# A change to a kernel

A Trainium2 kernel in Tile. Each change is traced through the code before it is run; then its result is given, and at the end why.

## The inputs

From the reference program:

~~~python
D_MODEL = 2048
BATCH = 1
SEQ = 256
DEPTH = 2
CHUNK = 64
N_A_LAYERS = DEPTH // 2
N_B_LAYERS = DEPTH - N_A_LAYERS
RWKV_HEAD = 64
RWKV_HEADS = D_MODEL // RWKV_HEAD
DECAY_LORA = 96
AAA_LORA = 96
MV_LORA = 64
GATE_LORA = 256
N_MIX = 6
LNX_EPS = 1e-5 * RWKV_HEAD
FOX_HEAD = 128
FOX_HEADS = D_MODEL // FOX_HEAD
Q_BLOCK = 128
D_FF = 4 * D_MODEL
RMS_EPS = 1e-6
kernel_name = "rwkv7_fox_yoco_hybrid"
_drawn_inputs = setup_inputs
def setup_inputs(seed: int = 0) -> dict:
    key = jax.random.key(seed)
    ks = iter(jax.random.split(key, 40))
    D = D_MODEL
    nrm = lambda shape, scale: jax.random.normal(next(ks), shape, jnp.float32) * scale
    unif = lambda shape, lo, hi: jax.random.uniform(next(ks), shape, jnp.float32, lo, hi)
    na, nb = N_A_LAYERS, N_B_LAYERS
    return {
        "x": nrm((BATCH, SEQ, D), 1.0),
        "mix_norm": 1.0 + nrm((DEPTH, D), 0.02),
        "ffn_norm": 1.0 + nrm((DEPTH, D), 0.02),
        "final_norm": 1.0 + nrm((D,), 0.02),
        "rwkv_x_mix": unif((na, N_MIX, D), 0.0, 1.0),
        "rwkv_w_rkv": nrm((na, 3, D, D), D ** -0.5),
        "rwkv_w0": unif((na, D), -6.0, -1.0),
        "rwkv_w1": nrm((na, D, DECAY_LORA), D ** -0.5),
        "rwkv_w2": nrm((na, DECAY_LORA, D), 0.5 * DECAY_LORA ** -0.5),
        "rwkv_a0": nrm((na, D), 0.1),
        "rwkv_a1": nrm((na, D, AAA_LORA), D ** -0.5),
        "rwkv_a2": nrm((na, AAA_LORA, D), AAA_LORA ** -0.5),
        "rwkv_v0": nrm((na - 1, D), 0.1),
        "rwkv_v1": nrm((na - 1, D, MV_LORA), D ** -0.5),
        "rwkv_v2": nrm((na - 1, MV_LORA, D), MV_LORA ** -0.5),
        "rwkv_g1": nrm((na, D, GATE_LORA), D ** -0.5),
        "rwkv_g2": nrm((na, GATE_LORA, D), GATE_LORA ** -0.5),
        "rwkv_k_k": 0.85 + nrm((na, D), 0.02),
        "rwkv_k_a": 1.0 + nrm((na, D), 0.02),
        "rwkv_r_k": nrm((na, RWKV_HEADS, RWKV_HEAD), 0.1),
        "rwkv_lnx_w": 1.0 + nrm((na, D), 0.02),
        "rwkv_lnx_b": nrm((na, D), 0.02),
        "rwkv_w_o": nrm((na, D, D), D ** -0.5),
        "kv_norm": 1.0 + nrm((D,), 0.02),
        "w_kvf": nrm((D, 2 * D + FOX_HEADS), D ** -0.5),
        "b_f": nrm((FOX_HEADS,), 0.1),
        "fox_w_q": nrm((nb, D, D), D ** -0.5),
        "fox_w_o": nrm((nb, D, D), D ** -0.5),
        "mlp_w_up": nrm((DEPTH, D, D_FF), D ** -0.5),
        "mlp_w_down": nrm((DEPTH, D_FF, D), D_FF ** -0.5),
    }
def setup_inputs(seed=0):
    import zlib
    import numpy as np
    out = dict(_drawn_inputs(seed))
    spreads = {}
    factors = {'final_norm': 25.468,
     'rwkv_w1': 4.344,
     'rwkv_w2': 4.286,
     'rwkv_k_k': 17.761,
     'rwkv_k_a': 4.313,
     'rwkv_lnx_w': 5.174,
     'rwkv_lnx_b': 4.873,
     'kv_norm': 16.942,
     'b_f': 2.721,
     'ffn_norm': 2.735}
    for name, (base, spread) in spreads.items():
        noise = np.random.default_rng([zlib.crc32(name.encode()), seed]).standard_normal(out[name].shape)
        drawn = base * np.exp(spread * noise) if base else spread * noise
        out[name] = __import__('jax').numpy.asarray(drawn.astype(out[name].dtype))
    for name, factor in factors.items():
        out[name] = (out[name] * factor).astype(out[name].dtype)
    return out
~~~

## The kernel

This version passes the check below. Parts that the changes do not touch are left out, as marked.

~~~python
import math
from collections import deque
from contextlib import ExitStack
import numpy as np
import concourse.bass as bass
import concourse.tile as tile
from concourse import mybir
from concourse._compat import with_exitstack
F32 = mybir.dt.float32
F32R = mybir.dt.float32r
F16 = mybir.dt.float16
AF = mybir.ActivationFunctionType
ALU = mybir.AluOpType
PSUM = bass.MemoryType.PSUM
DRAM = bass.MemoryType.DRAM
P = 128
T = 256
D = 2048
KT = D // P
FF = 4 * D
CH = 64
NCH = T // CH
NPAIR = D // P
HEADS = 16
LN_EPS = 1e-5 * 64
RMS_EPS = 1e-6
CDEC = math.exp(-0.5)
NEG = -1.0e30
WK, WSP = 2, 4
VEC = ["mix0", "mix1", "ffn0", "ffn1", "fin", "kvn", "xm0", "xm1", "xm2", "xm3", "xm4", "xm5",
       "w0", "a0", "kk", "ka", "rk", "lnw", "lnb"]
VIX = {n: i for i, n in enumerate(VEC)}
C32 = {"ident": 128, "mle": 64, "mlt": 64, "nmlt": 64, "onesbd": 128, "scan": 256, "causal": 128}
C16 = {"ib0t": 64, "ids": 64, "ib0": 64, "ib1": 64, "ib2": 64, "ib3": 64, "ib4": 64, "ib5": 64}
def _offsets(d):
    o, r = 0, {}
    for k, n in d.items():
        r[k] = (o, n)
        o += n
    return r, o
C32_OFF, C32_N = _offsets(C32)
C16_OFF, C16_N = _offsets(C16)
def shape_constants():
# ... lines 44 to 52 left out
    c["scan"] = np.tile((np.arange(T) % CH != 0)[None, :], (P, 1))
    c["causal"] = np.where(p[None, :] <= p[:, None], 0.0, NEG)
    a32 = np.concatenate([np.asarray(c[k], np.float32) for k in C32], axis=1)
    e = {}
    for s in range(6):
        b = 1 << s
        m = half & (q[:, None] // (2 * b) == q[None, :] // (2 * b)) & (q[:, None] // b % 2 == 1) \
            & (q[None, :] // b % 2 == 0)
        f = np.eye(P) - m
        e[f"ib{s}"] = np.concatenate([f[0:CH, 0:CH], f[CH:P, CH:P]], axis=0)
        if s == 0:
            e["ib0t"] = np.concatenate([f[0:CH, 0:CH].T, f[CH:P, CH:P].T], axis=0)
    e["ids"] = np.concatenate([np.eye(CH), np.eye(CH)], axis=0)
    a16 = np.concatenate([np.asarray(e[k], np.float16) for k in C16], axis=1)
    return np.ascontiguousarray(a32), np.ascontiguousarray(a16)
ENG = {
    "kssh": "S", "kssl": "V", "ev0": "S", "ev1": "V", "mixl": "V", "kkn": "V", "wcc": "S", "kka": "V", "bka": "V",
    "bkb": "V", "bh": "S", "chh": "V", "cl": "V", "yi": "V", "yc": "S", "xc": "S", "ra": "G", "dg": "G", "bt": "S",
    "kt": "S", "yn": "V", "sw": "G", "zt": "V", "ua": "S", "ub": "S", "yt": "V", "ctr": "V", "ygt": "V", "rk": "G",
}
MIX = {
    "h": (1, 0), "k": (4, 4), "r": (2, 2), "v": (3, 3), "w": (1, 1), "a": (1, 1), "g": (3, 3),
}
G4 = range(4)
STREAMS_A = (["first", "ln", "h", "mk"] + [f"gk{g}" for g in G4] + ["la", "lw", "lg", "gate"] + [f"prep{u}" for u in range(8)]
             + ["mr"] + [f"gr{g}" for g in G4] + ["mv"] + [f"gv{g}" for g in G4] + [f"inv{u}" for u in range(8)])
STREAMS_B = [f"rec{u}" for u in range(8)] + ["wo2", "wo3", "wo0", "wo1", "xl0", "xl1"] + [f"wt{g}" for g in G4]
ORDER_A = STREAMS_A
ORDER_B = STREAMS_B
class Tape:
    def __init__(self):
        self.ops = None
    def record(self, gen):
        self.ops, self.step = [], 0
        for _ in gen:
            self.step += 1
        ops, self.ops = self.ops, None
        return ops
class Tap:
    def __init__(self, tape, eng, letter):
        self._t, self._e, self._l = tape, eng, letter
    def __getattr__(self, name):
        f = getattr(self._e, name)
        def call(*a, **k):
            if self._t.ops is None:
                return f(*a, **k)
            self._t.ops.append((self._l, self._t.step, f, a, k))
        return call
def emit(stream, op):
    return op[2](*op[3], **op[4])
@with_exitstack
def trunk_kernel(ctx: ExitStack, tc: tile.TileContext, xin, vecs, bfv, c32, c16, w_rkv, w1, w2, a1, a2, g1, g2,
# ... lines 105 to 108 left out
    PE, S, V, G, Q = (Tap(tape, e, n) for e, n in ((nc.tensor, "P"), (nc.scalar, "S"), (nc.vector, "V"),
                                                   (nc.gpsimd, "G"), (nc.sync, "Q")))
    mm = PE.matmul
    act = S.activation
    dma = ldma = sdma = Q.dma_start
    cpool = ctx.enter_context(tc.tile_pool(name="const", bufs=1))
    wraw = ctx.enter_context(tc.tile_pool(name="wraw", bufs=4))
    wsp = ctx.enter_context(tc.tile_pool(name="wsp", bufs=5))
    big = ctx.enter_context(tc.tile_pool(name="big", bufs=1))
    psm = ctx.enter_context(tc.tile_pool(name="psm", bufs=4, space=PSUM))
    pss = ctx.enter_context(tc.tile_pool(name="pss", bufs=4, space=PSUM))
    dpool = ctx.enter_context(tc.tile_pool(name="scratch", bufs=1, space=DRAM))
    opA = big.tile([P, KT, 2, T], F32R, name="opA")
    opB = big.tile([P, KT, 2, T], F32R, name="opB")
    opAH, opAL, opBH, opBL = opA[:, :, 0, :], opA[:, :, 1, :], opB[:, :, 0, :], opB[:, :, 1, :]
    xT = big.tile([P, KT, T], F32, name="xT")
    xsrc = xin.rearrange("(k p) t -> p k t", p=P)
    XG = ((0, 4), (4, 8), (8, 12), (12, 16))
    for k0, k1 in XG:
        dma(xT[:, k0:k1, :], xsrc[:, k0:k1, :])
    vec = cpool.tile([P, len(VEC) * KT], F32, name="vec")
    dma(vec, vecs)
    k32 = cpool.tile([P, C32_N], F32, name="k32")
    dma(k32, c32)
    k16 = cpool.tile([P, C16_N], F16, name="k16")
    dma(k16, c16)
    bf = cpool.tile([HEADS, 1], F32, name="bf")
    dma(bf, bfv)
    ones = cpool.tile([P, P], F32, name="ones")
    G.memset(ones, 1.0)
    eps_r = cpool.tile([P, 1], F32, name="eps_r")
    G.memset(eps_r, RMS_EPS)
    eps_l = cpool.tile([P, 1], F32, name="eps_l")
    G.memset(eps_l, LN_EPS)
    negv = cpool.tile([P, 2 * KT], F32, name="negv")
    def C(n):
        o, m = (C32_OFF[n] if n in C32_OFF else C16_OFF[n])
        return (k32 if n in C32_OFF else k16)[:, o:o + m]
    def vcol(n, k):
        i = VIX[n] * KT + k
        return vec[:, i:i + 1]
    V.tensor_scalar(negv[:, 0:KT], vec[:, VIX["w0"] * KT:VIX["w0"] * KT + KT], -1.0, None, op0=ALU.mult)
    V.tensor_scalar(negv[:, KT:2 * KT], vec[:, VIX["a0"] * KT:VIX["a0"] * KT + KT], -1.0, None, op0=ALU.mult)
    def cp(n, o, i):
        if ENG[n] == "S":
            S.copy(o, i)
        else:
            (V if ENG[n] == "V" else G).tensor_copy(o, i)
    def tt(n, o, a, b, op):
        (V if ENG[n] == "V" else G).tensor_tensor(o, a, b, op=op)
    def side(name):
        return pss.tile([P, 512], F32, tag="side", name=name)
    def bcast(ap, n):
        return ap[:, None, :].to_broadcast([ap.shape[0], n, ap.shape[1]])
    def load_split(src, p, nk, n, per=1, wraw=wraw, wsp=wsp):
        raw = wraw.tile([p, nk, n], F32, tag="wr", name="wr")
        if callable(src):
            src(raw)
        else:
            dma(raw, src)
        hl = []
        for k in range(0, nk, per):
            h = wsp.tile([p, per, n], F32R, tag="wh", name="wh")
            S.copy(h, raw[:, k:k + per, :])
            lo = wsp.tile([p, per, n], F32R, tag="wl", name="wl")
            V.tensor_tensor(lo, raw[:, k:k + per, :], h.bitcast(F32), op=ALU.subtract)
            hl += [(h[:, i, :], lo[:, i, :]) for i in range(per)]
        return hl
    def mm3(ps, wh, wl, xh, xl, first, last, bank_first=True):
        mm(ps, wh, xh, start=first and bank_first, stop=False, skip_group_check=True)
        mm(ps, wh, xl, start=False, stop=False, skip_group_check=True)
        mm(ps, wl, xh, start=False, stop=last, skip_group_check=True)
    def by_pair(w, k0, col):
        def load(raw):
            for q in range(2):
                dma(raw[q * CH:(q + 1) * CH], w[(k0 + q) * P:(k0 + q + 1) * P, col:col + 512]
                    .rearrange("(h v) n -> v h n", h=2))
        return load
    def gemm_steps(w, col, xh, xl, evac, ks=None, ps=None, ready=None, pairs=False):
        ks = list(range(KT)) if ks is None else list(ks)
        if ps is None:
            ps = []
        fresh = not ps
        if fresh:
            ps += [psm.tile([P, 2, T], F32, tag="mm", name="mm") for _ in range(2)]
        for k0 in ks[::2]:
            hl = load_split(by_pair(w, k0, col) if pairs else
                            w[k0 * P:(k0 + 2) * P, col:col + 512].rearrange("(k p) n -> p k n", p=P), P, 2, 512)
            for kk in range(2):
                k = k0 + kk
                assert ready is None or ready(k)
                h, lo = hl[kk]
                for m in range(4):
                    mm3(ps[m // 2][:, m % 2, :], h[:, m * P:(m + 1) * P], lo[:, m * P:(m + 1) * P],
                        xh[:, k, :], xl[:, k, :], k == ks[0] and fresh, k == KT - 1, m % 2 == 0)
                yield
        if evac is not None:
            for b in range(2):
                evac(b, ps[b])
    wide = {"n": 1}
    def wide_sums(w, col, x, wpools, per=2):
        wide["n"] += 1
        ps = [(psm if wide["n"] % 2 else pss).tile([P, 512], F32, tag="mm" if wide["n"] % 2 else "side", name="mmw")
              for _ in range(4)]
        for k0 in range(0, KT, WK):
            hl = load_split(w[k0 * P:(k0 + WK) * P, col:col + 512].rearrange("(k p) n -> p k n", p=P), P, WK, 512, per,
                            *wpools)
            for k1 in range(0, WK, 2):
                ks = [(k0 + k1 + i, *hl[k1 + i]) for i in range(2)]
                for k, h, _ in ks:
                    for m in range(4):
                        mm(ps[m], h[:, m * P:(m + 1) * P], x[:, k].rearrange("p h t -> p (h t)"), start=k == 0,
                           stop=False, skip_group_check=True)
                for k, _, lo in ks:
                    for m in range(4):
                        mm(ps[m][:, 0:T], lo[:, m * P:(m + 1) * P], x[:, k, 0, :], start=False, stop=k == KT - 1,
                           skip_group_check=True)
        return ps
    def narrow_steps(w, col, x, evac, ks=None, ps=None):
        ks = list(range(KT)) if ks is None else list(ks)
        ps = [] if ps is None else ps
        if not ps:
            ps += [psm.tile([P, 512], F32, tag="mm", name="mmn") for _ in range(2)]
        for k0 in ks[::4]:
            hl = load_split(w[k0 * P:(k0 + 4) * P, col:col + 256].rearrange("(k p) n -> p k n", p=P), P, 4, 256, 2)
            for i in range(4):
                for m in range(2):
                    mm(ps[m], hl[i][0][:, m * P:(m + 1) * P], x[:, k0 + i].rearrange("p h t -> p (h t)"),
                       start=k0 + i == 0, stop=False, skip_group_check=True)
            for i in range(4):
                for m in range(2):
                    mm(ps[m][:, 0:T], hl[i][1][:, m * P:(m + 1) * P], x[:, k0 + i, 0, :], start=False,
                       stop=k0 + i == KT - 1, skip_group_check=True)
            yield
        if evac is not None:
            evac(ps)
    def gemm_wide(w, col, x, name, pool, wpools, evac):
        ps = wide_sums(w, col, x, wpools)
        for b in range(2):
            t = pool.tile([P, 2, T], F32, tag=name, name=name, bufs=3)
            for j in range(2):
                S.copy(t[:, j, :], ps[2 * b + j][:, T:2 * T])
                V.tensor_tensor(t[:, j, :], ps[2 * b + j][:, 0:T], t[:, j, :], op=ALU.add)
            evac(b, t)
    def gemm_group(*args, **kw):
        for _ in gemm_steps(*args, **kw):
            pass
    all_ops = {}
    def record(names):
        for n in names:
            all_ops[n] = tape.record(streams[n])
            continue
            last = None
            for op in []:
                if op[0] != "P" or op[:2] != last:
                    rec.setdefault(n + op[0], deque()).append([])
                rec[n + op[0]][-1].append(op)
                last = op[:2]
    last = {}
    def replay(order):
        for n in order:
            for op in all_ops[n]:
                last[op[0]] = emit(n, op)
    def merge(*parts):
        live = [[g, n, 0] for g, n in parts]
        while live:
            s = min(live, key=lambda e: e[2] / e[1])
            try:
                next(s[0])
                s[2] += 1
            except StopIteration:
                live.remove(s)
    def chain(*gens):
        for g in gens:
            yield from g
    class Norm:
        def __init__(self, pool, name):
            self.pool, self.name = pool, name
            self.acc = pool.tile([P, 2, T], F32, tag="nacc", name="nacc")
            self.first, self.tail = True, []
        def add(self, kp, last=False):
            xs = xT[:, 2 * kp:2 * kp + 2, :]
            if last:
                self.tail.append(self.pool.tile([P, 2, T], F32, tag="nsq", name="nsq"))
                if len(self.tail) == 1:
                    act(self.tail[-1], xs, AF.Square)
                else:
                    V.tensor_tensor(self.tail[-1], xs, xs, op=ALU.mult)
            elif self.first:
                act(self.acc, xs, AF.Square)
                self.first = False
            else:
                sq = self.pool.tile([P, 2, T], F32, tag="nsq", name="nsq")
                act(sq, xs, AF.Square)
                G.tensor_tensor(self.acc, self.acc, sq, op=ALU.add)
        def ln(self):
            ps = side("nps")[:, 0:T]
            parts = [self.acc[:, 0, :], self.acc[:, 1, :]]
            parts += [t[:, j, :] for t in self.tail for j in range(2)]
            for j, t in enumerate(parts):
                mm(ps, ones, t, start=j == 0, stop=j == len(parts) - 1)
            self.l = self.pool.tile([P, T], F32, tag="nln", name="nln")
            act(self.l, ps, AF.Ln, bias=eps_r, scale=1.0 / D)
        def power(self, e, tag, scale=None):
            r = self.pool.tile([P, T], F32, tag=tag, name=tag)
            act(r, self.l, AF.Exp, scale=e)
            if scale is not None:
                V.tensor_scalar(r, r, scale, None, op0=ALU.mult)
            return r
    def operand(gain, kp, oh, ol):
        for k in (2 * kp, 2 * kp + 1):
            act(oh[:, k, :], xT[:, k, :], AF.Copy, scale=vcol(gain, k))
            V.scalar_tensor_tensor(ol[:, k, :], xT[:, k, :], vcol(gain, k), oh[:, k, :].bitcast(F32),
                                   op0=ALU.mult, op1=ALU.subtract)
    def split(src, oh, ol, gp=False):
        S.copy(oh, src)
        (G if gp else V).tensor_tensor(ol, src, oh.bitcast(F32), op=ALU.subtract)
    def mlp(layer, norm, pool, wpools, a, b, final):
        wide["n"] = 1
        y = pool.tile([P, 2, D], F32, tag="y", name="y", bufs=1)
        late = []
        def down_group(c, g):
            pool_, tag = ((pss, "side"), (psm, "mm"))[g // 2]
            ps = [pool_.tile([P, 512], F32, tag=tag, name="mmd") for _ in range(2)]
# ... lines 333 to 352 left out
        def finish(g):
            for j in range(2):
                kp = 2 * g + j
                tp = side("ytp").rearrange("p (k t) -> p k t", k=2)
                for kk in range(2):
                    for i in range(2):
                        n = (2 * kp + kk) * P
                        PE.transpose(tp[:, kk, i * P:(i + 1) * P], y[:, i, n:n + P], C("ident"))
                xs = xT[:, 2 * kp:2 * kp + 2, :]
                V.tensor_tensor(xs, tp, xs, op=ALU.add)
                final(kp)
        for c in range(FF // D):
            for g in range(4):
                def up_evac(i, t, g=g):
                    act(t, t, AF.Relu)
                    s = pool.tile([P, 2, T], F32, tag="ms", name="ms", bufs=3)
                    G.tensor_tensor(s, t, t, op=ALU.mult)
                    k = 4 * g + 2 * i
                    split(s, b[:, k:k + 2, 0, :], b[:, k:k + 2, 1, :])
                gemm_wide(w_up[layer], c * D + g * 512, a, "mt", pool, wpools, up_evac)
                if c == 0 and g == 1:
                    norm.ln()
                    r2 = norm.power(-1.0, "nr2")
                if c == 0 and g == 3:
# ... lines 377 to 379 left out
                    rc = pool.tile([P, 2], F32, tag="rc", name="rc", bufs=1)
# ... lines 381 to 386 left out
    HA, HB = H = slice(0, 64), slice(64, 128)
    OWN, SWAP = 0, 1
    U = NPAIR // 2
    def scratch(name, w=2 * T):
        return dpool.tile([U, P, w], F32, name=name)
    s_r, s_g, s_k2, s_e3, s_at, s_b, s_k, s_y, s_zk, s_p = (
        scratch(f"s_{n}") for n in ("r", "g", "k2", "e3", "at", "b", "k", "y", "zk", "p"))
    s_v = scratch("v")
    WC = cpool.tile([P, NPAIR, NCH], F32, name="WC")
    def fl(t):
        return t.rearrange("p a b -> p (a b)") if len(t.shape) == 3 else t.rearrange("p a b c -> p (a b c)")
    def c3(t):
        return t.rearrange("p (c t) -> p c t", c=NCH)
    def c8(t):
        if len(t.shape) == 3:
            return t.rearrange("p q (c t) -> p (q c) t", c=NCH)
        return t.rearrange("p q c t -> p (q c) t")
    evpool = ctx.enter_context(tc.tile_pool(name="evac", bufs=2))
    def evac_copy(t, b, ps):
        cp(f"ev{b}", t, ps)
    def spill_evac(dst, g):
        def ev(b, ps):
            t = evpool.tile([P, 2, T], F32, tag="ev", name="ev")
            evac_copy(t, b, ps)
            sdma(dst[2 * g + b], fl(t))
        return ev
    ipctx, ppctx = ExitStack(), ExitStack()
    ip = ipctx.enter_context(tc.tile_pool(name="inv", bufs=1, reuse_waits="tile"))
    pp = ppctx.enter_context(tc.tile_pool(name="proj", bufs=1, reuse_waits="tile"))
    hT = pp.tile([P, KT, T + 1], F32, name="hT")
    dT = xT
    lnp = cpool.tile([P, 2, KT], F32, name="lnp")
    def ln_steps():
        assert VIX["lnb"] == VIX["lnw"] + 1
        cols = vec[:, VIX["lnw"] * KT:(VIX["lnb"] + 1) * KT].rearrange("p (w u q) -> p q w u", w=2, q=2)
        for h in range(2):
            ps = side(f"lnp{h}")[:, 0:KT].rearrange("p (w u) -> p w u", w=2)
            for q in range(2):
                mm(ps[H[q]], C("ident")[H[h], H[h]], cols[H[h], q], start=True, stop=True, skip_group_check=True)
            V.tensor_copy(lnp.rearrange("p w (u h) -> p h w u", h=2)[:, h], ps)
        yield
    gh = pp.tile([P, 2, T], F32, name="gh")
    rs = gh[:, 0, :]
    def first_steps():
# ... lines 431 to 434 left out
        ps = side("hps")[:, 0:T]
        for i, (k0, k1) in enumerate(XG):
# ... lines 437 to 446 left out
        act(rs, ps, AF.Ln, bias=eps_r, scale=1.0 / D)
        act(rs, rs, AF.Exp, scale=-0.5)
    mixed = {"h": 0, 0: 0, 1: 0, 2: 0}
    def on(n):
        return lambda k: k % MIX[n][0] < MIX[n][1]
    def h_d(k):
        V.scalar_tensor_tensor(hT[:, k, 1:], xT[:, k, :], vcol("mix0", k), rs, op0=ALU.mult, op1=ALU.mult)
        (V if on("h")(k) else G).tensor_tensor(dT[:, k, :], hT[:, k, 0:T], hT[:, k, 1:], op=ALU.subtract)
    def h_steps():
        for k in range(KT):
            h_d(k)
            mixed["h"] = k + 1
            yield
    def mix(n, k, fast):
        assert k < mixed["h"]
        xs = pp.tile([P, T], F32, tag="xs", name="xs", bufs=3)
        if fast:
            V.scalar_tensor_tensor(xs, dT[:, k, :], vcol(f"xm{n}", k), hT[:, k, 1:], op0=ALU.mult, op1=ALU.add)
        else:
            act(xs, dT[:, k, :], AF.Copy, scale=vcol(f"xm{n}", k))
            G.tensor_tensor(xs, xs, hT[:, k, 1:], op=ALU.add)
        return xs
    def mix_steps(n, oh, ol, fast):
        for k in range(KT):
            split(mix(n, k, fast(k)), oh[:, k, :], ol[:, k, :], ENG["mixl"] == "G")
            mixed[n] = k + 1
            yield
    def lora_in(n, w, rank, nk, fast, done):
        nm = (rank + P - 1) // P
        ps = side("lps").rearrange("p (m t) -> p m t", m=2)
        for k0 in range(0, KT, nk):
            raw = wraw.tile([P, nk, rank], F32, tag="wr", name="wr")
            dma(raw, w[k0 * P:(k0 + nk) * P, :].rearrange("(k p) n -> p k n", p=P))
            for kk in range(nk):
                k = k0 + kk
                xs = mix(n, k, fast(k))
                for m in range(nm):
                    c0, c1 = m * P, min(rank, (m + 1) * P)
                    mm(ps[0:c1 - c0, m, :], raw[:, kk, c0:c1], xs, start=k == 0 and m == 0, stop=k == KT - 1,
                       skip_group_check=True)
                yield
        done(ps)
    def sigmoid_tail(o, e):
        act(e, e, AF.Ln, bias=ones[0:e.shape[0], 0:1])
        act(o, e, AF.Exp, scale=-1.0)
    th = pp.tile([96, T], F32, name="th")
    ah = pp.tile([96, T], F32, name="ah")
    def w_done(ps):
        act(th, ps[0:96, 0, :], AF.Exp, scale=-2.0)
        sigmoid_tail(th, th)
        V.tensor_scalar(th, th, 2.0, -1.0, op0=ALU.mult, op1=ALU.add)
    def a_done(ps):
        S.copy(ah, ps[0:96, 0, :])
    def g_done(ps):
        act(gh, ps, AF.Exp, scale=-1.0)
        sigmoid_tail(gh, gh)
    def gate_steps():
        for g in range(4):
            raw = wraw.tile([P, 2, 512], F32, tag="wr", name="wr")
            dma(raw, g2[:, 512 * g:512 * g + 512].rearrange("(k p) n -> p k n", p=P))
            ev = spill_evac(s_g, g)
            for b in range(2):
                ps = psm.tile([P, 2, T], F32, tag="mm", name="mmg")
                for m in range(2):
                    c = (2 * b + m) * P
                    for kk in range(2):
                        mm(ps[:, m, :], raw[:, kk, c:c + P], gh[:, kk, :], start=kk == 0 and m == 0, stop=kk == 1,
                           skip_group_check=True)
                ev(b, ps)
                yield
    onesr = cpool.tile([P, P], F32R, name="onesr")
    V.tensor_copy(onesr, C("onesbd"))
    def head_sum(name, pool, x):
        h = pool.tile([P, 2 * T], F32R, tag="hsh", name="hsh", bufs=1)
        lo = pool.tile([P, 2 * T], F32R, tag="hsl", name="hsl", bufs=1)
        cp(name + "h", h, fl(x))
        tt(name + "l", lo, fl(x), h.bitcast(F32), ALU.subtract)
        ps = side(name)
        mm(ps, onesr, h, start=True, stop=False)
        mm(ps, onesr, lo, start=False, stop=True)
        return ps
    kraw = {}
    def k_evac(g):
        def ev(b, ps):
            t = pp.tile([P, 2, T], F32, tag="kr", name="kr", bufs=4)
            evac_copy(t, b, ps)
            kraw[2 * g + b] = t
        return ev
    wa = {}
    finished = set()
    def prep_steps(u):
        p0 = 2 * u
        if u % 2 == 0:
            g = u // 2
            for n, w in (("w", w2), ("a", a2)):
                wa[n] = pp.tile([96, 512], F32, tag=f"{n}2", name=f"{n}2", bufs=1)
                dma(wa[n], w[:, 512 * g:512 * g + 512])
        def tmp(tag, bufs=1):
            return pp.tile([P, 2, T], F32, tag=tag, name=tag, bufs=bufs)
        cs, a = tmp("cs"), tmp("ka")
        kr = kraw[u]
        kk, sq = tmp("kkk"), tmp("ksq")
        for q in range(2):
            act(kk[:, q, :], kr[:, q, :], AF.Copy, scale=vcol("kk", p0 + q))
        act(sq, kk, AF.Square)
        ss = head_sum("kss", pp, sq)
        V.tensor_scalar(fl(sq), ss, 1e-24, None, op0=ALU.max)
        yield
        for w, x, bias, dst in ((wa["w"], th, 0, cs), (wa["a"], ah, KT, a)):
            ps = side("lo2").rearrange("p (m t) -> p m t", m=2)
            for m in range(2):
                c = (2 * (u % 2) + m) * P
                mm(ps[:, m, :], w[:, c:c + P], x, start=m == 0, stop=True, skip_group_check=True)
            for m in range(2):
                i = bias + p0 + m
                act(dst[:, m, :], ps[:, m, :], AF.Exp, scale=-1.0, bias=negv[:, i:i + 1])
            sigmoid_tail(dst, dst)
            yield
        act(sq, sq, AF.Ln)
        act(sq, sq, AF.Exp, scale=-0.5)
        tt("kkn", kk, kk, sq, ALU.mult)
        for m in range(2):
            V.tensor_tensor_scan(cs[:, m, :], C("scan"), cs[:, m, :], 0.0, op0=ALU.mult, op1=ALU.add)
        yield
        e1 = pp.tile([P, 2 * NCH, CH], F32, tag="ke", name="ke")
        act(e1, c8(cs), AF.Exp, scale=-CDEC)
        cp("wcc", WC[:, p0:p0 + 2, :], e1[:, :, CH - 1].rearrange("p (q c) -> p q c", q=2))
        sdma(s_e3[u].rearrange("p (c t) -> p c t", t=CH), e1)
        e2 = cs
        act(e2, cs, AF.Exp, scale=CDEC)
        k2 = tmp("kk2")
        for q in range(2):
            V.tensor_scalar(k2[:, q, :], a[:, q, :], -1.0, vcol("ka", p0 + q), op0=ALU.add, op1=ALU.mult)
        V.scalar_tensor_tensor(k2, k2, 1.0, kr, op0=ALU.add, op1=ALU.mult)
        sdma(s_k2[u], fl(k2))
        yield
        at = sq
        V.tensor_scalar(c8(at)[:, :, 0], c8(kk)[:, :, 0], -1.0, None, op0=ALU.mult)
        V.scalar_tensor_tensor(c8(at)[:, :, 1:CH], c8(kk)[:, :, 1:CH], -1.0, e1[:, :, 0:CH - 1], op0=ALU.mult,
                               op1=ALU.mult)
        sdma(s_at[u], fl(at))
        tt("kka", kk, kk, a, ALU.mult)
        for n, x, dst in (("bkb", kk, s_b), ("bka", k2, s_k)):
            t = tmp("bk", 2)
            tt(n, t, x, e2, ALU.mult)
            sdma(dst[u], fl(t))
        yield
    PREP = 6
    def inv_steps(u):
        def t16(tag, bufs=2):
            return ip.tile([P, 8, CH], F16, tag=tag, name=tag, bufs=bufs)
        def prods(*jobs):
            ps = [side(j[0]).rearrange("p (c t) -> p c t", t=CH) for j in jobs]
            for c in range(8):
                for f in range(len(jobs[0][1])):
                    for j, (_, factors, si, so) in enumerate(jobs):
                        lhs, rhs = factors[f]
                        for h in range(2):
                            a, o = H[h ^ si], H[h ^ so]
                            mm(ps[j][o, c, :], lhs[a, c, :], rhs[a, c, :] if len(rhs.shape) == 3 else rhs[a],
                               start=f == 0, stop=f == len(factors) - 1, skip_group_check=True)
            return ps
        AT = ip.tile([P, 8, CH], F32, tag="AT", name="AT")
        Bi, Ki = (ip.tile([P, 8, CH], F32, tag=n, name=n) for n in ("Bi", "Ki"))
# ... lines 611 to 614 left out
        gb = side("g1b").rearrange("p (c t) -> p c t", t=CH)
        gk = side("g1k").rearrange("p (c t) -> p c t", t=CH)
        for c in range(8):
            for hs in (HA, HB):
                mm(gb[hs, c, :], Bi[hs, c, :], AT[hs, c, :], start=True, stop=True, skip_group_check=True)
            for hs, ho in ((HA, HB), (HB, HA)):
                mm(gk[ho, c, :], Ki[hs, c, :], AT[hs, c, :], start=True, stop=True, skip_group_check=True)
        cn = ip.tile([P, 8, CH], F32, tag="cn", name="cn", bufs=2)
        V.tensor_tensor(cn, gb, bcast(C("nmlt"), 8), op=ALU.mult)
        yield
        zk = ip.tile([P, 8, CH], F32, tag="zk", name="zk")
        V.tensor_tensor(zk, gk, bcast(C("mlt"), 8), op=ALU.mult)
        sdma(s_zk[u], zk.rearrange("p c t -> p (c t)"))
        bh = t16("bh")
        cp("bh", bh, cn)
# ... lines 630 to 632 left out
        ps, = prods(("i0", ((chh, C("ids")),), OWN, OWN))
# ... lines 634 to 636 left out
        tt("cl", cl, cn, bh, ALU.subtract)
        for s in range(1, 6):
            t1 = t16("t1")
            at = OWN if s == 1 else SWAP
            ps, = prods(("i1", ((chh, X),), OWN, at))
            V.tensor_tensor(t1, ps, bcast(C(f"ib{s}"), 8), op=ALU.mult)
            yield
            xp, yp = prods(("i2", ((Y, t1),), at, OWN), ("i3", ((t1, Y),), at, SWAP if s < 5 else OWN))
            X, Y = t16("X"), t16("Y")
            cp("xc", X, xp)
            cp("yc", Y, yp)
            yield
        ps, = prods(("i4", ((chh, X), (cl, X)), OWN, OWN))
        t1 = t16("t1")
        V.tensor_tensor(t1, bcast(C("ids"), 8), ps, op=ALU.subtract)
        yield
        ps, = prods(("i5", ((t1, Y),), OWN, OWN))
        Yf = ip.tile([P, 8, CH], F32, tag="cn", name="Yf", bufs=2)
        V.tensor_tensor(Yf, Y, ps, op=ALU.add)
        sdma(s_y[u], Yf.rearrange("p c t -> p (c t)"))
        yield
    INV = 17
    def gk(g):
        return gemm_steps(w_rkv[1], 512 * g, opBH, opBL, k_evac(g), ready=lambda k: k < mixed[1])
    def gr(g):
        return gemm_steps(w_rkv[0], 512 * g, opAH, opAL, spill_evac(s_r, g), ready=lambda k: k < mixed[0])
    def gv(g):
        ps = [psm.tile([P, 512], F32, tag="mm", name="mmv") for _ in range(2)]
        for k0 in range(0, KT, 2):
            hl = load_split(w_rkv[2][k0 * P:(k0 + 2) * P, 512 * g:512 * g + 512].rearrange("(k p) n -> p k n", p=P),
                            P, 2, 512)
            for kk in range(2):
                k, (h, lo) = k0 + kk, hl[kk]
                assert k < mixed[2]
                for i in range(2):
                    t = slice(i * P, (i + 1) * P)
                    mm(ps[i], opBH[:, k, t], h, start=k == 0, stop=False)
                    mm(ps[i], opBL[:, k, t], h, start=False, stop=False)
                    mm(ps[i], opBH[:, k, t], lo, start=False, stop=k == KT - 1)
                yield
        for i in range(2):
            t = evpool.tile([P, 2, T], F32, tag="ev", name="ev")
            cp(f"ev{i}", fl(t).rearrange("p (h q n) -> p q h n", h=2, n=CH),
               ps[i].rearrange("p (q h n) -> p q h n", h=2, n=CH))
            for h in range(2):
                for j in range(2):
                    c = 2 * i + j
                    sdma(s_v[2 * g:2 * g + 2, CH * (1 - h):CH * (2 - h), P * c:P * c + P].rearrange("u p n -> p u n"),
                         t[H[j], h, :].rearrange("p (u n) -> p u n", u=2))
    streams, rec = {"first": first_steps(), "ln": ln_steps(), "h": h_steps(), "mk": mix_steps(1, opBH, opBL, on("k")), "mr": mix_steps(0, opAH, opAL, on("r")),
                    "mv": mix_steps(2, opBH, opBL, on("v")), "lw": lora_in(3, w1, 96, 8, on("w"), w_done),
                    "la": lora_in(4, a1, 96, 8, on("a"), a_done), "lg": lora_in(5, g1, 256, 4, on("g"), g_done),
                    "gate": gate_steps()}, {}
    for g in range(4):
        streams[f"gk{g}"], streams[f"gr{g}"], streams[f"gv{g}"] = gk(g), gr(g), gv(g)
    for u in range(U):
        streams[f"prep{u}"], streams[f"inv{u}"] = prep_steps(u), inv_steps(u)
    record(STREAMS_A)
    replay(ORDER_A)
    ppctx.close()
    rpctx = ExitStack()
    rp = rpctx.enter_context(tc.tile_pool(name="rec", bufs=2, reuse_waits="tile"))
    def rec_steps(u):
        p0 = 2 * u
        half = xT[:, 8 * (u % 2):8 * (u % 2) + 8, :].rearrange("p k t -> p (k t)")
        RA = half[:, 0:1024].rearrange("p (h q c n) -> p h q c n", q=2, c=NCH, h=2)
        RD = half[:, 1024:2048].rearrange("p (x n) -> p x n", x=2)
        R8, dg = (RD[:, x].rearrange("p (c t) -> p c t", t=CH) for x in range(2))
        L2 = rp.tile([P, 2, NCH, 2, 2 * CH], F32, tag="L2", name="L2", bufs=2)
        Yf = rp.tile([P, 2, NCH, CH], F32, tag="yf", name="yf", bufs=2)
        Tt = rp.tile([P, 2, NCH, 2, CH], F32, tag="Tt", name="Tt", bufs=2)
        def ld(tag, s, bufs=1):
            t = rp.tile([P, 2, T], F32, tag=tag, name=tag, bufs=bufs)
            ldma(fl(t), s[u])
            return t
        b8, k8 = c8(ld("b", s_b)), c8(ld("k", s_k))
        r, e3, k2 = ld("r", s_r), ld("e3", s_e3), ld("k2", s_k2)
        for h in range(2):
            own, other = H[h], H[1 - h]
            ldma(RA[own, h].rearrange("p q c n -> p (q c n)"), s_at[u, own])
            ldma(RA[other, h].rearrange("p q c n -> p (q c n)"), s_zk[u, other])
            ldma(Tt[other, h].rearrange("p c q n -> p (c q n)"), s_v[u, other])
        ldma(fl(Yf), s_y[u])
        Vt = rp.tile([P, NCH, P], F32, tag="Vt", name="Vt", bufs=1)
        for h in range(2):
            ldma(Vt[H[h]].rearrange("p c n -> p (c n)"), s_v[u, H[1 - h]])
        gt = rp.tile([P, 2, T], F32, tag="gt", name="gt", bufs=1)
# ... lines 724 to 732 left out
        for q in range(2):
# ... lines 734 to 744 left out
            yield
        tt("rk", fl(k2), fl(k2), fl(r), ALU.mult)
        bp = [side(f"bs{h}")[:, 0:T] for h in range(2)]
        for q in range(2):
# ... lines 749 to 751 left out
        vb = rp.tile([P, 2, T], F32, tag="vb", name="vb", bufs=2)
        for h in range(2):
            S.copy(vb[:, h, :], bp[h])
        yield
        def turned(name, src):
            ps = side(name).rearrange("p (h c t) -> p h c t", h=2, c=NCH)
            for c in range(NCH):
                PE.transpose(ps[:, :, c, :], src(c), C("ident"))
            return ps.rearrange("p h c t -> p h (c t)")
        V.tensor_tensor(vb, turned("vT", lambda c: Vt[:, c, :]), vb, op=ALU.mult)
        yield
        yt = rp.tile([P, NCH, 2, CH], F32, tag="yt", name="yt", bufs=1)
        for c in range(NCH):
            zt = rp.tile([P, 2, CH], F32, tag="zt", name="zt", bufs=2)
# ... lines 766 to 775 left out
            if c < NCH - 1:
                sw = rp.tile([P, 2, 2, CH], F32, tag="sw", name="sw", bufs=1)
# ... lines 778 to 795 left out
            for h in range(2):
                S.copy(yt[H[1 - h], c], bank[H[1 - h], 2 + h])
            yield
        y3 = yt.rearrange("p c q v -> p (c q) v")
        st = rp.tile([P, 8], F32, tag="st", name="st")
        V.tensor_reduce(st, y3, axis=mybir.AxisListType.X, op=ALU.add)
        V.tensor_scalar(st, st, 1.0 / 64, None, op0=ALU.mult)
        tt("ctr", y3, y3, st[:, :, None].to_broadcast([P, 8, CH]), ALU.subtract)
        sq = rp.tile([P, 8, CH], F32, tag="ysq", name="ysq", bufs=1)
        act(sq, y3, AF.Square)
        var = rp.tile([P, 8], F32, tag="var", name="var")
        V.tensor_reduce(var, sq, axis=mybir.AxisListType.X, op=ALU.add)
# ... lines 808 to 811 left out
        yield
        yp = turned("yT", lambda c: yt[:, c].rearrange("p q v -> p (q v)"))
        y = rp.tile([P, 2, T], F32, tag="ysq", name="y", bufs=1)
        for h in range(2):
            act(y[:, h, :], yp[:, 1 - h, :], AF.Identity, scale=lnp[:, 0, p0 + h:p0 + h + 1],
                bias=lnp[:, 1, p0 + h:p0 + h + 1])
        V.tensor_tensor(fl(y), fl(y), fl(vb), op=ALU.add)
        yield
        tt("ygt", fl(y), fl(y), fl(gt), ALU.mult)
        split(y, opAH[:, p0:p0 + 2, :], opAL[:, p0:p0 + 2, :])
        yield
    def x_steps(i):
        for k in range(8 * i, 8 * i + 8, 4):
            ldma(xT[:, k:k + 4, :], xsrc[:, k:k + 4, :])
        yield
    def wt_steps(g):
        if g >= 2:
            for b in range(2):
                kp = 2 * g + b
                part = evpool.tile([P, 2, T], F32, tag="ev", name="part")
                ldma(fl(part), s_p[kp])
                xs = xT[:, 2 * kp:2 * kp + 2, :]
                G.tensor_tensor(xs, xs, part, op=ALU.add)
            yield
        def ev(b, ps):
            kp = 2 * g + b
            xs = xT[:, 2 * kp:2 * kp + 2, :]
            V.tensor_tensor(xs, ps, xs, op=ALU.add)
            operand("ffn0", kp, opBH, opBL)
        yield from gemm_steps(w_o, 512 * g, opAH, opAL, ev, range(12, 16), po[g] if g < 2 else None, pairs=True)
    po = [[], []]
    for u in range(U):
        streams[f"rec{u}"] = rec_steps(u)
    for i in range(2):
        streams[f"wo{i}"] = gemm_steps(w_o, 512 * i, opAH, opAL, None, range(0, 12), po[i], pairs=True)
        streams[f"wo{2 + i}"] = gemm_steps(w_o, 1024 + 512 * i, opAH, opAL, spill_evac(s_p, 2 + i), range(0, 12), pairs=True)
        streams[f"xl{i}"] = x_steps(i)
    for g in G4:
        streams[f"wt{g}"] = wt_steps(g)
    record(STREAMS_B)
    replay(ORDER_B)
    assert not any(rec.values())
    rpctx.close()
    ipctx.close()
    npool = ctx.enter_context(tc.tile_pool(name="norm", bufs=2, reuse_waits="tile"))
    norm = Norm(npool, "n0")
    norm2 = Norm(npool, "n1")
    def after0(kp):
        norm2.add(kp)
        operand("kvn", kp, opBH, opBL)
    with ExitStack() as behind, tc.tile_pool(name="msp0", bufs=WSP, reuse_waits="tile") as ms, \
            tc.tile_pool(name="mlp0", bufs=2, reuse_waits="tile") as mp:
        for ins in last.values():
            behind.enter_context(tc.issue_after(ins.ins))
        for kp in range(KT // 2):
            norm.add(kp)
        mlp(0, norm, mp, (wraw, ms), opB, opA, after0)
    s_c = dpool.tile([HEADS, T], F32, name="s_c")
    norm3 = Norm(npool, "n2")
    with tc.tile_pool(name="fox", bufs=2, reuse_waits="tile") as fp:
        kT = fp.tile([P, HEADS, T], F32, name="kT", bufs=1)
        vS = fp.tile([P, 2, HEADS, P], F32, name="vS", bufs=1)
        cT = fp.tile([P, 2, HEADS], F32, name="cT", bufs=1)
        def scaled(g):
            for m in (4 * g, 4 * g + 2):
                V.tensor_tensor(kT[:, m:m + 2, :], kT[:, m:m + 2, :], bcast(rkv, 2), op=ALU.mult)
        wide["n"] = 0
        for g in range(4):
            ps = wide_sums(w_kvf, 512 * g, opB, (wraw, wsp), 1)
            for m in range(4):
                kt = kT[:, 4 * g + m, :]
                S.copy(kt, ps[m][:, T:2 * T])
                V.tensor_tensor(kt, ps[m][:, 0:T], kt, op=ALU.add)
            if g == 2:
                norm2.ln()
                rkv = norm2.power(-0.5, "nr1")
                raw = wraw.tile([P, KT, HEADS], F32, tag="wr", name="wr")
                dma(raw, w_kvf[:, 2 * D:2 * D + HEADS].rearrange("(k p) n -> p k n", p=P))
                wg = fp.tile([P, KT, 2, HEADS], F32R, name="wg", bufs=1)
                S.copy(wg[:, :, 0, :], raw)
                V.tensor_tensor(wg[:, :, 1, :], raw, wg[:, :, 0, :].bitcast(F32), op=ALU.subtract)
                zq = side("zq")[0:2 * HEADS, :]
                for k in range(KT):
                    mm(zq, wg[:, k].rearrange("p h n -> p (h n)"), opB[:, k].rearrange("p h t -> p (h t)"),
                       start=k == 0, stop=k == KT - 1)
                zs = fp.tile([2 * HEADS, 2 * T], F32, name="zs", bufs=1)
                S.copy(zs, zq)
                for j in range(3):
                    scaled(j)
        scaled(3)
        sel = fp.tile([2 * HEADS, HEADS], F32, name="sel", bufs=1)
# ... lines 903 to 906 left out
        z = fp.tile([HEADS, T], F32, name="z", bufs=1)
        za = fp.tile([HEADS, T], F32, name="za", bufs=1)
        V.tensor_tensor(z, zp, rkv[0:HEADS, :], op=ALU.mult)
        V.tensor_scalar(z, z, bf, None, op0=ALU.add)
        V.tensor_scalar(za, z, -1.0, None, op0=ALU.mult)
        V.tensor_tensor(za, z, za, op=ALU.max)
        act(za, za, AF.Exp, scale=-1.0)
        act(za, za, AF.Ln, bias=ones[0:HEADS, 0:1])
        V.scalar_tensor_tensor(z, z, 0.0, za, op0=ALU.min, op1=ALU.subtract)
        V.memset(za, 1.0)
        cum = fp.tile([HEADS, T], F32, name="cum", bufs=1)
        V.tensor_tensor_scan(cum, za, z, 0.0, op0=ALU.mult, op1=ALU.add)
# ... lines 919 to 924 left out
        rT = fp.tile([P, 2], F32, name="rT", bufs=1)
# ... lines 926 to 929 left out
        for g in range(4):
            ps = [psm.tile([P, 512], F32, tag="mm", name="mmv") for _ in range(2)]
            for k0 in range(0, KT, 2):
                c = D + 512 * g
                hl = load_split(w_kvf[k0 * P:(k0 + 2) * P, c:c + 512].rearrange("(k p) n -> p k n", p=P), P, 2, 512)
                for kk in range(2):
                    k = k0 + kk
                    for i in range(2):
                        t = slice(i * P, (i + 1) * P)
                        mm(ps[i], opBH[:, k, t], hl[kk][0], start=k == 0, stop=False)
                        mm(ps[i], opBL[:, k, t], hl[kk][0], start=False, stop=False)
                        mm(ps[i], opBH[:, k, t], hl[kk][1], start=False, stop=k == KT - 1)
            act(vS[:, 0, 4 * g:4 * g + 4, :], ps[0].rearrange("p (h d) -> p h d", d=P), AF.Copy, scale=rT[:, 0:1])
            V.tensor_scalar(vS[:, 1, 4 * g:4 * g + 4, :], ps[1].rearrange("p (h d) -> p h d", d=P), rT[:, 1:2], None,
                            op0=ALU.mult)
            for k in range(2 * g, 2 * g + 2):
                operand("mix1", k, opAH, opAL)
        rq = norm2.power(-0.5, "nrq", 128 ** -0.5)
        def head_steps(h):
            qT = qs[h // 2][:, h % 2, :]
            csb = fp.tile([P, 3 * P], F32, tag="csb", name="csb", bufs=3)
# ... lines 951 to 957 left out
            lg = fp.tile([P, 3 * P], F32, tag="lg", name="lg", bufs=2)
            st = fp.tile([P, 8], F32, tag="fst", name="fst", bufs=4)
            for b in range(2):
                n0, n1 = (0, P) if b == 0 else (P, 3 * P)
                V.scalar_tensor_tensor(lg[:, n0:n1], sp[:, n0:n1], cT[:, b, h:h + 1], csb[:, n0:n1],
                                       op0=ALU.add, op1=ALU.subtract)
                V.tensor_reduce(st[:, b:b + 1], lg[:, n0:n1], axis=mybir.AxisListType.X, op=ALU.max)
            V.tensor_scalar(st[:, 2:4], st[:, 0:2], -1.0, None, op0=ALU.mult)
            for b in range(2):
                n0, n1 = (0, P) if b == 0 else (P, 3 * P)
                act(lg[:, n0:n1], lg[:, n0:n1], AF.Exp, bias=st[:, 2 + b:3 + b], accum_out=st[:, 4 + b:5 + b])
            V.reciprocal(st[:, 6:8], st[:, 4:6])
            for b in range(2):
                n0, n1 = (0, P) if b == 0 else (P, 3 * P)
                V.tensor_scalar(lg[:, n0:n1], lg[:, n0:n1], st[:, 6 + b:7 + b], None, op0=ALU.mult)
            yield
            tp = side("ptp")
            for i in range(3):
                PE.transpose(tp[:, i * P:(i + 1) * P], lg[:, i * P:(i + 1) * P], C("ident"))
            pt = fp.tile([P, 3 * P], F32, tag="pt", name="pt", bufs=2)
            S.copy(pt, tp[:, 0:3 * P])
            yield
            op = side("op")[:, 0:T]
            mm(op, vS[:, 0, h, :], pt[:, 0:T], start=True, stop=False)
            mm(op[:, P:T], vS[:, 1, h, :], pt[:, T:3 * P], start=False, stop=True)
            o = fp.tile([P, T], F32, tag="o", name="o", bufs=2)
            V.tensor_copy(o, op)
            split(o, opBH[:, h, :], opBL[:, h, :])
            yield
        qs = {}
        def q_group(g):
            def q_ev(ps):
                qT = fp.tile([P, 2, T], F32, tag="qT", name="qT", bufs=5)
                for j in range(2):
                    S.copy(qT[:, j, :], ps[j][:, T:2 * T])
                    V.tensor_tensor(qT[:, j, :], ps[j][:, 0:T], qT[:, j, :], op=ALU.add)
                V.tensor_tensor(qT, qT, bcast(rq, 2), op=ALU.mult)
                qs[g] = qT
            return narrow_steps(fox_q, 256 * g, opA, q_ev)
        def heads(g):
            live = [head_steps(4 * g + j) for j in range(4)]
            for t in range(4 + 2 * 3):
                for j in range(4):
                    if 0 <= t - 2 * j < 4:
                        next(live[j])
                yield
        po = [[], []]
        merge((chain(q_group(0), q_group(1)), 8))
        for g in range(1, 4):
            merge((chain(q_group(2 * g), q_group(2 * g + 1)), 8), (heads(g - 1), 10))
        merge((chain(*[narrow_steps(fox_o, 256 * g, opB, None, range(12), po[g]) for g in range(2)]), 6),
              (heads(3), 10))
        for g in range(8):
            def fo_evac(ps, kp=g):
                for j in range(2):
                    for i in range(2):
                        xs = xT[:, 2 * kp + j, :]
                        V.tensor_tensor(xs, ps[j][:, i * T:(i + 1) * T], xs, op=ALU.add)
                norm3.add(kp)
                operand("ffn1", kp, opAH, opAL)
            steps = narrow_steps(fox_o, 256 * g, opB, fo_evac, range(12, 16) if g < 2 else None,
                                 po[g] if g < 2 else None)
            for _ in steps:
                pass
    norm4 = Norm(npool, "n3")
    with tc.tile_pool(name="msp1", bufs=WSP, reuse_waits="tile") as ms, \
            tc.tile_pool(name="mlp1", bufs=2, reuse_waits="tile") as mp:
        def after1(kp):
            norm4.add(kp, kp >= KT // 2 - 2)
            if kp == KT // 2 - 2:
                return
            for k in range(2 * kp if kp < KT // 2 - 1 else 2 * kp - 2, 2 * kp + 2):
                act(xT[:, k, :], xT[:, k, :], AF.Copy, scale=vcol("fin", k))
        mlp(1, norm3, mp, (wraw, ms), opA, opB, after1)
        norm4.ln()
        rp = side("rf")[:, 0:T]
        act(rp, norm4.l, AF.Exp, scale=-0.5)
# ... lines 1035 to 1041 left out
def prepare(inputs):
    a = {k: np.asarray(v) for k, v in inputs.items()}
    def cols(v):
        return np.ascontiguousarray(np.asarray(v, np.float32).reshape(KT, P).T)
# ... lines 1046 to 1049 left out
    d = {
# ... lines 1051 to 1054 left out
        "c16": k16,
        "w_rkv": a["rwkv_w_rkv"][0],
        "w1": a["rwkv_w1"][0],
        "w2": a["rwkv_w2"][0],
# ... lines 1059 to 1070 left out
def build(nc, arrays):
    args = []
    for name, v in arrays.items():
        args.append(nc.dram_tensor(f"in_{name}_dram", v.shape, mybir.dt.from_np(v.dtype), kind="ExternalInput").ap())
    args.append(nc.dram_tensor("out_0_dram", (D, T), F32, kind="ExternalOutput").ap())
    with tile.TileContext(nc) as tc:
        trunk_kernel(tc, *args)
def kernel(**inputs):
    import concourse.bacc as _bacc
    from concourse.bass_utils import run_bass_kernel_spmd as _run
    arrays = prepare(inputs)
    nc = _bacc.Bacc("TRN2", target_bir_lowering=False, num_devices=1)
    build(nc, arrays)
    r = _run(nc, [{f"in_{k}_dram": v for k, v in arrays.items()}], core_ids=[0])
    return np.ascontiguousarray(r.results[0]["out_0_dram"].T)[None]
~~~

## The check

Each version is built for the chip and then run in the instruction-level simulator with its race detector on. The run must end, and the outputs must be finite and agree with the reference within bounds. A version can fail by a data race, a semaphore race, a deadlock, NaN or inf, wrong values, a read of memory that it has not written, or a refusal by the build. The simulator fills memory that was never written with NaN and refuses most reads of bytes that still belong to an earlier tile. Tile gives a tile its slot at its first write; tiles of one tag take their slots in the order in which the code first writes them, while other ready work may be reordered; a deadlock over slots is found when the kernel is built. The race detector takes semaphore waits and drains, with what follows from them, as order. Queue order serves between TensorE's matmuls and transposes, except in the row-tile case below; on another engine it does not order a compute instruction's write after an earlier compute instruction's read, whatever the distance. It also counts as data races, when nothing orders them, two engines on one PSUM bank and 32-partition quadrant, reads included; two matmuls from different row tiles of one tiling mode into one bank and quadrant; and two Pool instructions in which different Q7 cores both read or both write the same 16 partitions, the cores being counted from each operand's start partition. A wait on an engine's compute instruction covers its earlier compute instructions. Most reads of SBUF or PSUM bytes last written under another tensor's name are refused, padding included.

## Change 1, to the kernel above

~~~diff
--- before.py
+++ after.py
@@ -74,8 +74,8 @@
     "h": (1, 0), "k": (4, 4), "r": (2, 2), "v": (3, 3), "w": (1, 1), "a": (1, 1), "g": (3, 3),
 }
 G4 = range(4)
-STREAMS_A = (["first", "ln", "h", "mk"] + [f"gk{g}" for g in G4] + ["la", "lw", "lg", "gate"] + [f"prep{u}" for u in range(8)]
-             + ["mr"] + [f"gr{g}" for g in G4] + ["mv"] + [f"gv{g}" for g in G4] + [f"inv{u}" for u in range(8)])
+STREAMS_A = (["first", "ln", "h", "mk"] + [f"gk{u}" for u in range(8)] + ["la", "lw", "lg", "gate"] + [f"prep{u}" for u in range(8)]
+             + ["mr"] + [f"gr{u}" for u in range(8)] + ["mv"] + [f"gv{g}" for g in G4] + [f"inv{u}" for u in range(8)])
 STREAMS_B = [f"rec{u}" for u in range(8)] + ["wo2", "wo3", "wo0", "wo1", "xl0", "xl1"] + [f"wt{g}" for g in G4]
 ORDER_A = STREAMS_A
 ORDER_B = STREAMS_B
@@ -224,13 +224,18 @@
                         mm(ps[m][:, 0:T], lo[:, m * P:(m + 1) * P], x[:, k, 0, :], start=False, stop=k == KT - 1,
                            skip_group_check=True)
         return ps
-    def narrow_steps(w, col, x, evac, ks=None, ps=None):
+    def halves_sum(t, ps):
+        for j in range(2):
+            S.copy(t[:, j, :], ps[j][:, T:2 * T])
+            V.tensor_tensor(t[:, j, :], ps[j][:, 0:T], t[:, j, :], op=ALU.add)
+    def narrow_steps(w, col, x, evac, ks=None, ps=None, ready=None):
         ks = list(range(KT)) if ks is None else list(ks)
         ps = [] if ps is None else ps
         if not ps:
             ps += [psm.tile([P, 512], F32, tag="mm", name="mmn") for _ in range(2)]
         for k0 in ks[::4]:
             hl = load_split(w[k0 * P:(k0 + 4) * P, col:col + 256].rearrange("(k p) n -> p k n", p=P), P, 4, 256, 2)
+            assert ready is None or ready(k0 + 3)
             for i in range(4):
                 for m in range(2):
                     mm(ps[m], hl[i][0][:, m * P:(m + 1) * P], x[:, k0 + i].rearrange("p h t -> p (h t)"),
@@ -526,11 +531,16 @@
         mm(ps, onesr, lo, start=False, stop=True)
         return ps
     kraw = {}
-    def k_evac(g):
-        def ev(b, ps):
-            t = pp.tile([P, 2, T], F32, tag="kr", name="kr", bufs=4)
-            evac_copy(t, b, ps)
-            kraw[2 * g + b] = t
+    def k_evac(u):
+        def ev(ps):
+            kraw[u] = pp.tile([P, 2, T], F32, tag="kr", name="kr", bufs=4)
+            halves_sum(kraw[u], ps)
+        return ev
+    def r_evac(u):
+        def ev(ps):
+            t = evpool.tile([P, 2, T], F32, tag="ev", name="ev")
+            halves_sum(t, ps)
+            sdma(s_r[u], fl(t))
         return ev
     wa = {}
     finished = set()
@@ -657,9 +667,9 @@
         yield
     INV = 17
     def gk(g):
-        return gemm_steps(w_rkv[1], 512 * g, opBH, opBL, k_evac(g), ready=lambda k: k < mixed[1])
+        return narrow_steps(w_rkv[1], 256 * g, opB, k_evac(g), ready=lambda k: k < mixed[1])
     def gr(g):
-        return gemm_steps(w_rkv[0], 512 * g, opAH, opAL, spill_evac(s_r, g), ready=lambda k: k < mixed[0])
+        return narrow_steps(w_rkv[0], 256 * g, opA, r_evac(g), ready=lambda k: k < mixed[0])
     def gv(g):
         ps = [psm.tile([P, 512], F32, tag="mm", name="mmv") for _ in range(2)]
         for k0 in range(0, KT, 2):
@@ -688,8 +698,9 @@
                     "la": lora_in(4, a1, 96, 8, on("a"), a_done), "lg": lora_in(5, g1, 256, 4, on("g"), g_done),
                     "gate": gate_steps()}, {}
     for g in range(4):
-        streams[f"gk{g}"], streams[f"gr{g}"], streams[f"gv{g}"] = gk(g), gr(g), gv(g)
+        streams[f"gv{g}"] = gv(g)
     for u in range(U):
+        streams[f"gk{u}"], streams[f"gr{u}"] = gk(u), gr(u)
         streams[f"prep{u}"], streams[f"inv{u}"] = prep_steps(u), inv_steps(u)
     record(STREAMS_A)
     replay(ORDER_A)
~~~

### Trace

1. The diff, hunk by hunk.
 - `STREAMS_A`: `gk` and `gr` become eight streams each (`gk0`..`gk7`, `gr0`..`gr7`). The order of the other streams stays.
 - `halves_sum` is new: it reads PSUM `ps[j]` and writes a `[P, 2, T]` SBUF tile. `narrow_steps` gains `ready`.
 - `k_evac(u)` now writes one `kr` tile (pool `pp`, `bufs=4`) from two PSUM tiles. `r_evac(u)` writes one `ev` tile and sends it to `s_r[u]`.
 - `gk` and `gr` move from `gemm_steps` (512 columns) to `narrow_steps` (256 columns, tag `mm` in `psm`, operands `opB`/`opA` whole).
 - The stream dictionary is filled with `gk{u}`, `gr{u}` for u in 0..7.

2. Shapes and values of `narrow_steps`. `x[:, k0 + i].rearrange("p h t -> p (h t)")` is 512 fp32 columns, one bank. The high weights times `[xh | xl]` fill both halves, and low weights times `xh` add into `ps[m][:, 0:T]`. Summing the halves gives wh·xh + wh·xl + wl·xh, the three terms of `mm3`. For column block 256·u, m = 0, 1 gives feature tiles 2u and 2u+1, which is the pair that `prep_steps(u)` uses as `p0 = 2 * u`. The index `kraw[u]` matches, and `s_r[u]` matches the earlier `dst[2 * g + b]`. The arithmetic closes.

3. Accumulation flags. `start=k0 + i == 0` occurs once per bank, over all its 512 columns, and every later matmul has `start=False`. Each `ps[m]` is its own bank. The Trainium skill's PSUM page says that the first matmul of a group clears the bits of its bank and quadrants, and here no second group shares the bank. This closes.

4. Legality of `halves_sum`. `S.copy(t[:, j, :], ps[j][:, T:2 * T])` reads PSUM into SBUF. The vector add takes one PSUM input and one SBUF input, fp32 output. One PSUM input is allowed. Tile orders the add after the copy through `t`. Closed.

5. `ready`. `mk` is recorded before `gk0` and leaves `mixed[1] = 16`; `ready(k0 + 3)` tests 3, 7, 11, 15, all below 16. `mr` does the same for `gr`. No assertion fires. `kraw[u]` is set while recording `gk{u}`, before `prep{u}` is recorded.

6. Space. `wr` is `[P, 4, 256]` fp32, 4096 bytes as `[P, 2, 512]` was. `wh` and `wl` are `[P, 2, 256]`, 2048 bytes, as `[P, 1, 512]` was. `kr` and `ev` keep their shapes. Nothing grows.

7. Slots of `kr`. Eight tiles are written by `gk0`..`gk7`, with four slots, and all eight come in program order before `prep0`. Who frees `kr` slot 0? `prep_steps(0)` reads `kr` in `act(kk[:, q, :], kr[:, q, :], ...)` and again in `V.scalar_tensor_tensor(k2, k2, 1.0, kr, ...)`. The second needs `k2` from `a`, which comes from `ah` through `lo2`. `ah` is written by `a_done`, at the end of stream `la`. So no `kr` slot is released before `la` is complete. Can `la` complete while later `kr` writes wait?

8. The old arrangement as a count. A 512-column group filled two `kr` tiles from two `mm` banks. `gk0` and `gk1` filled the four slots. `gk2` and `gk3` ran all their matmuls into the four `psm` banks and waited there for `kr`. All their weights were consumed, so `wr`, `wh` and `wl` were free, and `la` and `lw` could load and run in `side` banks. `gate` waited for `mm`, but `prep0` needs nothing of `gate`. Thus four tiles in `kr` plus four in PSUM held all eight, and the scheme just fitted.

9. The new arrangement. A group fills one `kr` tile from two `mm` banks.
 - `gk0`..`gk3`: the four `kr` slots are filled with tiles 0..3, and their banks are released.
 - `gk4`: two banks, matmuls complete, then `S.copy(t[:, 0, :], ps[0][:, T:2 * T])` is the first write of `kr` tile 4 and waits for a slot.
 - `gk5`: the other two banks; it waits for `kr` tile 5.
 - `gk6`: `ps += [psm.tile([P, 512], F32, tag="mm", name="mmn") for _ in range(2)]` has no bank, since `psm` has `bufs=4`. Its first matmul waits on the evacuation of `gk4`.

 Four tiles in `kr` and two in PSUM make six, two short of eight.

10. Does a blocked `gk6` block `la`? `la` takes `raw = wraw.tile([P, nk, rank], F32, tag="wr", name="wr")`, the same tag `wr` with four slots. `gk6` and `gk7` write four `wr` tiles each, all before `la` in tag order. A `wr` tile is released when its `S.copy` and `V.tensor_tensor` splits are done, and those need `wh` and `wl` slots, five each (`wsp`, `bufs=5`).
 - `gk6`, `wr` tile 0: `wh` 0, 1. Tile 1: `wh` 2, 3. Tile 2: `wh` 4, and its second half needs a sixth `wh`.
 - No `wh` of `gk6` can be released, because its matmuls wait for a bank.
 - So `wr` tiles 0 and 1 of `gk6` are released; tiles 2 and 3 stay. `gk7` tiles 0 and 1 take the two free slots and stay, because their split needs `wh` slots later in order.
 - `gk7` tile 2 waits for `wr`, and `la`'s first load stands behind `gk7` tiles 2 and 3.

 Therefore `la` never receives its weights.

11. The cycle closed: `la`'s load needs `wr`; `wr` needs the splits of `gk6`; these need `wh`, freed by matmuls of `gk6`; those need an `mm` bank, freed by the evacuation of `gk4`; that needs a `kr` slot, freed by `prep0`; and `prep0`'s last read of `kr` needs `ah` from `la`. Can reordering break it? Each link is a data dependence or the order of first writes within one tag, so other ready work changes nothing. Another owner of `mm` in between could not help either: `gate` comes after `gk7` in that tag's order.

12. The `gr` streams. Their `ev` tiles (`bufs=2`) are freed by `sdma(s_r[u], fl(t))`, with no dependence on later streams, so no such cycle forms there. `rec_steps` reads `s_r[u]` in the same pair layout as before.

13. Partly omitted lines (`first_steps`, `inv_steps`, `rec_steps`) do not touch this chain: the pools and orders that form it are all printed. Operand legality, arithmetic and space closed, and no race was seen ahead of it. The wait cycle over `kr`, `mm`, `wh` and `wr` holds on every schedule, and it would be met while the kernel is built. The forecast is a deadlock.

Verdict before the run: it deadlocks (chance of passing: 4 in 100).

### Result

The version deadlocked.

~~~text
DeadlockException: Deadlock detected!
Tile w2_439 (needed by I-2377, InstDMACopy from kernel.py::102) is waiting for a slot of tag 'w2' (without tag= or offset=, a tile's tag is its name) of pool 'proj' (bufs=1); all of that tag's slots are held by w2_411.
Tile a2_440 (needed by I-2378, InstDMACopy from kernel.py::102) is waiting for a slot of tag 'a2' (without tag= or offset=, a tile's tag is its name) of pool 'proj' (bufs=1); all of that tag's slots are held by a2_412.
Tile xs_337 (needed by I-2120, InstTensorScalarPtr from kernel.py::102) is waiting for a slot of tag 'xs' (without tag= or offset=, a tile's tag is its name) of pool 'proj' (bufs=3); all of that tag's slots are held by xs_334, xs_335, xs_336.
Tile kkk_428 (needed by I-2336, InstActivation from kernel.py::102) is waiting for a slot of tag 'kkk' (without tag= or offset=, a tile's tag is its name) of pool 'proj' (bufs=1); all of that tag's slots are held by kkk_415.
Tile kr_262 (needed by I-1845, InstTensorCopy from kernel.py::102) is waiting for a slot of tag 'kr' (without tag= or offset=, a tile's tag is its name) of pool 'proj' (bufs=4); all of that tag's slots are held by kr_170, kr_193, kr_216, kr_239.
Tile wh_301 (needed by I-1982, InstTensorCopy from kernel.py::102) is waiting for a slot of tag 'wh' (without tag= or offset=, a tile's tag is its name) of pool 'wsp' (bufs=5); all of that tag's slots are held by wh_289, wh_291, wh_294, wh_296, wh_299.
Tile mmn_286 (needed by I-1942, InstMatmult from kernel.py::102) is waiting for a slot of tag 'mm' of pool 'psm' (bufs=4); all of that tag's slots are held by mmn_240, mmn_241, mmn_263, mmn_264.
Tile wr_321 (needed by I-2067, InstDMACopy from kernel.py::102) is waiting for a slot of tag 'wr' (without tag= or offset=, a tile's tag is its name) of pool 'wraw' (bufs=4); all of that tag's slots are held by wr_298, wr_303, wr_311, wr_316.
[cut]
~~~

## Trying a fix

Steps 9 to 11 found this: `kr_262` is `gk4`'s tile, `mmn_286` opens `gk6`, `wh_301` is its sixth half, and `wr_321` is `gk7`'s third load, ahead of `la`. The message is cut. `prep0` to `prep3` must precede `gk4`; reordering `STREAMS_A` needs no space.

~~~diff
--- before.py
+++ after.py
@@ -75,5 +75,6 @@
 }
 G4 = range(4)
-STREAMS_A = (["first", "ln", "h", "mk"] + [f"gk{u}" for u in range(8)] + ["la", "lw", "lg", "gate"] + [f"prep{u}" for u in range(8)]
+STREAMS_A = (["first", "ln", "h", "mk"] + [f"gk{u}" for u in range(4)] + ["la", "lw", "lg", "gate"] + [f"prep{u}" for u in range(4)]
+             + [f"gk{u}" for u in range(4, 8)] + [f"prep{u}" for u in range(4, 8)]
              + ["mr"] + [f"gr{u}" for u in range(8)] + ["mv"] + [f"gv{g}" for g in G4] + [f"inv{u}" for u in range(8)])
 STREAMS_B = [f"rec{u}" for u in range(8)] + ["wo2", "wo3", "wo0", "wo1", "xl0", "xl1"] + [f"wt{g}" for g in G4]
~~~

Tiles 0 to 3 fill the four `kr` slots, and `prep0` to `prep3` read them before `gk4` to `gk7` write again in program order. The loads of `la` no longer stand behind a blocked group. `opB` keeps its `mk` values until `mv`, and each `kraw[u]` is recorded before its `prep`. No tile grows. The remaining risk is a race or a numerical fault that the deadlock hid; none is seen. Chance of passing: 90 in 100.

The patched version passed the check.

The run confirms the cure in the checker: the build completes and the values agree; the patched version was not run on a chip. Eight narrow groups stay. Given up is running `gk4` to `gk7` ahead of `la`, `lw`, `lg` and `gate` in tag order.

"`prep0` to `prep3` must precede `gk4`" is too strong: by the counts of steps 9 and 10, `gk4` and `gk5` can wait in the four `psm` banks with their `wr` and `wh` slots free, so moving only `gk6` and `gk7` behind `la`, `lw` and `lg` should also break the cycle. That order was not run. Six `kr` slots would be another place, if space allows.

## Why change 1 failed

Tiles of one tag are first written in program order, so once loads that cannot be split fill the `wr` slots, every later load under that tag is stalled too. The stall must not stand in front of work that frees it. Before the change, one bank held a whole pair of feature tiles, so four `kr` slots and four banks held all eight results. With half a pair to a bank, they hold six.

On a chip. The build stops while the instructions are being ordered, so no program exists and nothing reaches a chip.

The trace in hindsight. The forecast was right. Steps 9 to 11 decided it and hold: "two short of eight", then the chain through `kr`, `mm`, `wh` and `wr` back to `la`. Step 13's remark on the omitted parts rests on unseen lines, but the chain does not use them. The failing build could not test the values of steps 2 to 4; the patched version keeps those lines, and its pass agrees with them.

To carry over. When a change makes each accumulator bank hold less of a result, recount how many results the output slots and banks together can hold before the read that frees a slot can run, and follow any later load that shares a weight tag with the stalled work.
